# A change to a kernel

A Trainium2 kernel in Tile for eight cores. Each change is traced through the code before it is run; then its result is given, and at the end why.

## The inputs

From the reference program:

~~~python
D_MODEL = 1024
BATCH = 1
SEQ = 512
DEPTH = 2
GRID_W = 64
CTX_LEN = 256
MIX_WIDTH = D_MODEL
RET_WIDTH = MIX_WIDTH // 2
RET_HEADS = 8
RET_HEAD_DIM = RET_WIDTH // RET_HEADS
FOURIER_WIDTH = MIX_WIDTH // 4
FOURIER_GROUPS = 4
CONV_WIDTH = MIX_WIDTH // 4
CONV_GROUPS = 4
CHUNK = 128
ROPE_BASE = 10000.0
FFN_HIDDEN = ((8 * D_MODEL // 3 + 127) // 128) * 128
EPS = 1e-6
Q0 = 0
K0 = Q0 + RET_WIDTH
V0 = K0 + RET_WIDTH
G0 = V0 + RET_WIDTH
F0 = G0 + RET_WIDTH
CB0 = F0 + FOURIER_WIDTH
CC0 = CB0 + CONV_WIDTH
CH0 = CC0 + CONV_WIDTH
IN_WIDTH = CH0 + CONV_WIDTH
kernel_name = 'hybrid_retention_fourier_shortconv_dit'
_drawn_inputs = setup_float32
def setup_float32(seed: int = 0) -> dict:
    key = jax.random.key(0)
    ks = jax.random.split(key, 14)
    f32 = jnp.float32
    def nrm(k, shape, scale):
        return jax.random.normal(k, shape, f32) * scale
    base = np.log(2.0 ** (5.0 + np.arange(RET_HEADS)) - 1.0).astype(np.float32)
    return {
        'x': nrm(ks[0], (BATCH, SEQ, D_MODEL), 1.0),
        'c': nrm(ks[1], (BATCH, D_MODEL), 1.0),
        'ctx': nrm(ks[2], (BATCH, CTX_LEN, D_MODEL), 1.0),
        'c_ctx': nrm(ks[3], (D_MODEL,), 1.0),
        'w_mod': nrm(ks[4], (DEPTH, D_MODEL, 6 * D_MODEL), D_MODEL ** -0.5),
        'b_mod': nrm(ks[5], (DEPTH, 6 * D_MODEL), 0.02),
        'w_in': nrm(ks[6], (DEPTH, D_MODEL, IN_WIDTH), D_MODEL ** -0.5),
        'ret_decay_logit': jnp.asarray(base) + nrm(ks[7], (DEPTH, 2, RET_HEADS), 0.1),
        'mix_conv_w': nrm(ks[8], (DEPTH, 3, CONV_WIDTH), 3 ** -0.5),
        'w_out': nrm(ks[9], (DEPTH, MIX_WIDTH, D_MODEL), MIX_WIDTH ** -0.5),
        'ffn_w_up': nrm(ks[10], (DEPTH, D_MODEL, 2 * FFN_HIDDEN), D_MODEL ** -0.5),
        'ffn_conv_w': nrm(ks[11], (DEPTH, 3, 2 * FFN_HIDDEN), 3 ** -0.5),
        'ffn_w_down': nrm(ks[12], (DEPTH, FFN_HIDDEN, D_MODEL), FFN_HIDDEN ** -0.5),
        'final_norm_g': 1.0 + nrm(ks[13], (D_MODEL,), 0.05),
    }
def setup_float32(seed=0):
    import zlib
    import numpy as np
    out = dict(_drawn_inputs(seed))
    spreads = {}
    factors = {}
    for name, (base, spread) in spreads.items():
        noise = np.random.default_rng([zlib.crc32(name.encode()), seed]).standard_normal(out[name].shape)
        drawn = base * np.exp(spread * noise) if base else spread * noise
        out[name] = __import__('jax').numpy.asarray(drawn.astype(out[name].dtype))
    for name, factor in factors.items():
        out[name] = (out[name] * factor).astype(out[name].dtype)
    return out
def setup_inputs():
    return {k: jnp.asarray(v).astype(jnp.bfloat16) for k, v in setup_float32(0).items()}
~~~

## The kernel

This version passes the check below.

~~~python
import numpy as np
import ml_dtypes
import concourse.bass as bass
from concourse import mybir
F32 = mybir.dt.float32
BF = mybir.dt.bfloat16
ALU = mybir.AluOpType
ACTF = mybir.ActivationFunctionType
AXES = ("core_a", "core_b", "hbm")
GROUPS = [list(range(8))]
EPS = 1e-6
HP = 352
PS = (128, 128, 96)
def input_shard_spec():
    return {
        "c": (None, AXES),
        "c_ctx": (AXES,),
        "w_mod": (None, AXES, None),
        "ret_decay_logit": (None, None, AXES),
        "mix_conv_w": (None, None, AXES),
        "ffn_w_down": (None, AXES, None),
    }
def _bf(a):
    return np.ascontiguousarray(a.astype(ml_dtypes.bfloat16))
def _tables():
    tau = np.arange(256)[:, None].astype(np.float64)
    s = np.arange(256)[None, :].astype(np.float64)
    ae = 2 * np.pi * tau * (2 * s) / 512
    ao = 2 * np.pi * tau * (2 * s + 1) / 512
    dft = np.stack([np.cos(ae), -np.sin(ae), np.cos(ao), -np.sin(ao)], axis=1)
    dft = dft.reshape(2, 128, 4, 256).transpose(1, 0, 2, 3)
    c = np.arange(64)[:, None].astype(np.float64)
    ch = np.zeros((8, 64, 64))
    for r in range(8):
        cp = (r % 2) * 32 + np.arange(32)[None, :]
        ch[r, :, :32] = np.cos(2 * np.pi * c * cp / 64) / 8
        ch[r, :, 32:] = np.sin(2 * np.pi * c * cp / 64) / 8
    t = np.arange(512)
    freq = 10000.0 ** (-np.arange(16) / 16.0)
    ang = np.concatenate([(t // 64)[:, None] * freq, (t % 64)[:, None] * freq], axis=1).T
    cos = np.tile(np.cos(ang), (4, 1))
    sin = np.concatenate([-np.sin(ang), np.sin(ang)] * 2, axis=0)
    rope = np.stack([cos, sin], axis=1)
    perm = np.zeros((128, 128))
    for m in range(128):
        b, d = divmod(m, 64)
        perm[b * 64 + (d + 32) % 64, m] = 1.0
    misc = np.concatenate([np.eye(128), perm], axis=1)
    return _bf(dft), _bf(ch), _bf(rope), _bf(misc)
def kernel(tc, ins, outs):
    nc = tc.nc
    out = outs[0]
    dft_np, ch_np, rope_np, misc_np = _tables()
    dft_d = nc.inline_tensor(dft_np, name="dft_tab")
    ch_d = nc.inline_tensor(ch_np, name="ch_tab")
    rope_d = nc.inline_tensor(rope_np, name="rope_tab")
    misc_d = nc.inline_tensor(misc_np, name="misc_tab")
    pid = nc.sync.partition_id()
    import contextlib
    from concourse.mybir import EngineType as ET
    with contextlib.ExitStack() as es:
        es.enter_context(tc.manual_schedule(engines={ET.PE, ET.DVE, ET.Activation, ET.SP}))
        W = es.enter_context(tc.sbuf_pool(name="w", bufs=1))
        X = es.enter_context(tc.sbuf_pool(name="xch", bufs=1))
        T = es.enter_context(tc.sbuf_pool(name="tmp", bufs=2))
        PM = es.enter_context(tc.psum_pool(name="pm", bufs=4))
        PA = es.enter_context(tc.psum_pool(name="pa", bufs=2))
        PT = es.enter_context(tc.psum_pool(name="pt", bufs=1))
        PJ = es.enter_context(tc.psum_pool(name="pj", bufs=1))
        dma = nc.sync.dma_start
        V = nc.vector
        misc = W.tile([128, 256], BF, name="misc")
        cc_raw = W.tile([128, 2], BF, name="cc_raw")
        xnat = W.tile([128, 1024], BF, name="xnat")
        wmc = {}
        def load_wm(l, c):
            t = X.tile([128, 2048], BF, name=f"wm{l}{c}", tag="wm", bufs=3)
            dma(out=t[:], in_=ins["w_mod"][l, :, c * 2048:(c + 1) * 2048])
            wmc[l, c] = t
        brow = W.tile([96, 128], BF, name="brow")
        dl = W.tile([128, 4], BF, name="dl")
        cwrow = W.tile([6, 2, HP], BF, name="cwrow")
        grow = W.tile([8, 128], BF, name="grow")
        mcw = W.tile([128, 6], BF, name="mcw")
        rope = W.tile([128, 2, 512], BF, name="rope")
        dft = W.tile([128, 2, 4, 256], BF, name="dft")
        chd = W.tile([64, 64], BF, name="chd")
        wi = [W.tile([128, 8, 224], BF, name=f"wi{l}") for l in range(2)]
        wv = [W.tile([128, 8, 192], BF, name=f"wv{l}") for l in range(2)]
        wf = [W.tile([128, 8, 64], BF, name=f"wf{l}") for l in range(2)]
        wo = [W.tile([128, 1024], BF, name=f"wo{l}") for l in range(2)]
        wu = [W.tile([128, 8, 2, HP], BF, name=f"wu{l}") for l in range(2)]
        wd = [W.tile([128, 3, 1024], BF, name=f"wd{l}") for l in range(2)]
        def load_wi(l):
            src = ins["w_in"][l].rearrange("(k p) n -> p k n", p=128)
            dma(out=wf[l][:], in_=src[:, :, bass.ds((pid // 2) * 64 + 2048, 64)])
            for (w_, o, n, base) in ((wi, 0, 64, 0), (wi, 64, 64, 512), (wv, 0, 64, 1024), (wv, 128, 64, 1536)):
                dma(out=w_[l][:, :, o:o + n], in_=src[:, :, bass.ds(pid * 64 + base, n)])
            for (o, base) in ((192, 2304), (128, 2560), (160, 2816)):
                dma(out=wi[l][:, :, o:o + 32], in_=src[:, :, bass.ds(pid * 32 + base, 32)])
        def load_wo(l):
            dma(out=wo[l][0:64, :], in_=ins["w_out"][l, bass.ds(pid * 64, 64), :])
            dma(out=wo[l][96:128, :], in_=ins["w_out"][l, bass.ds(pid * 32 + 512, 32), :])
            dma(out=wo[l][64:96, :], in_=ins["w_out"][l, bass.ds(pid * 32 + 768, 32), :])
        def load_ffn(l):
            src = ins["ffn_w_up"][l].rearrange("(k p) n -> p k n", p=128)
            for k in range(0, 8, 4):
                dma(out=wu[l][:, k:k + 4, 0, :], in_=src[:, k:k + 4, bass.ds(pid * HP, HP)])
                dma(out=wu[l][:, k:k + 4, 1, :], in_=src[:, k:k + 4, bass.ds(pid * HP + 2816, HP)])
            for k in range(3):
                dma(out=wd[l][:PS[k], k, :], in_=ins["ffn_w_down"][l, 128 * k:128 * k + PS[k], :])
        nc.scalar.dma_start(out=cc_raw[:, 0:1], in_=ins["c"].rearrange("o p -> p o"))
        nc.scalar.dma_start(out=cc_raw[:, 1:2], in_=ins["c_ctx"].rearrange("(p o) -> p o", o=1))
        dma(out=xnat[0:32, :], in_=ins["ctx"][0, bass.ds(pid * 32, 32), :])
        dma(out=xnat[32:64, :], in_=ins["x"][0, bass.ds(pid * 32, 32), :])
        dma(out=xnat[64:96, :], in_=ins["x"][0, bass.ds(pid * 32 + 256, 32), :])
        load_wm(0, 0)
        dma(out=misc[:], in_=misc_d[:, :])
        dma(out=brow[:], in_=ins["b_mod"].rearrange("l (t c) -> (l t) c", c=128))
        dma(out=dl[:], in_=ins["ret_decay_logit"].rearrange("l d o -> o (l d)").broadcast_to([128, 4]))
        dma(out=chd[:], in_=ch_d[bass.ds(pid, 1), :, :].rearrange("o a b -> (o a) b"))
        load_wi(0)
        dma(out=mcw[0:32, :], in_=ins["mix_conv_w"].rearrange("l t c -> c (l t)"))
        ident = misc[:, 0:128]
        perm = misc[:, 128:256]
        def ag(dst, src, pat, stream):
            with tc.collective(replica_groups=GROUPS, shared_outs=[dst], sems=1, stream=stream) as cc:
                (r,) = cc.sems
                inc = cc.remote_dma_broadcast_einops(dst, src, remote_sem=r, repeat=pat)
                cc.wait_inc(r, inc, acquire=[dst])
        def ag2(dst, src, stream):
            with tc.collective(replica_groups=GROUPS, shared_outs=[dst[:]], sems=1, stream=stream) as cc:
                (r,) = cc.sems
                inc = cc.remote_dma_broadcast_einops(dst[:], src, remote_sem=r, repeat="R (p f) c -> S (R p) f c",
                                                     sizes={"f": 2})
                cc.wait_inc(r, inc, acquire=[dst[:]])
        def a2a(dst, src, stream):
            with tc.collective(replica_groups=GROUPS, shared_outs=[dst], sems=1, stream=stream) as cc:
                (r,) = cc.sems
                inc = cc.remote_dma_broadcast_einops(dst, src, remote_sem=r, rearrange="R p S f -> S p R f")
                cc.wait_inc(r, inc, acquire=[dst])
        BN = "CAB"
        I32 = mybir.dt.int32
        C0, C1, C2 = 0.63541677, -0.04858394, 0.00166861
        SV = float(np.sqrt(C2 * 2.0 ** -64))
        QA = C1 * 2.0 ** -64 / SV
        QB = C0 * 2.0 ** -64
        def neg_rsqrt(src, n, rows=128):
            xe = T.tile([rows, n], F32, name="rq_x", tag=f"rq_x{n}")
            t = T.tile([rows, n], F32, name="rq_t", tag=f"rq_t{n}")
            w = T.tile([rows, n], F32, name="rq_w", tag=f"rq_w{n}")
            r = T.tile([rows, n], F32, name="rq_r", tag=f"rq_r{n}", bufs=3)
            V.tensor_scalar(out=xe[:], in0=src, scalar1=EPS, scalar2=None, op0=ALU.add)
            V.tensor_scalar(out=t[:].bitcast(I32), in0=xe[:].bitcast(I32), scalar1=1, scalar2=-1,
                            op0=ALU.logical_shift_right, op1=ALU.bitwise_xor)
            V.scalar_tensor_tensor(out=w[:], in0=t[:], scalar=2.0 ** -64, in1=t[:], op0=ALU.mult, op1=ALU.mult)
            V.scalar_tensor_tensor(out=w[:], in0=w[:], scalar=SV * 2.0 ** -64, in1=xe[:], op0=ALU.mult, op1=ALU.mult)
            V.scalar_tensor_tensor(out=w[:], in0=w[:], scalar=QA, in1=w[:], op0=ALU.add, op1=ALU.mult)
            V.scalar_tensor_tensor(out=r[:], in0=w[:], scalar=QB, in1=t[:], op0=ALU.add, op1=ALU.mult)
            return r
        ones = W.tile([128, 128], BF, name="ones")
        V.memset(ones[:], 1.0 / 1024)
        lnb = W.tile([128, 1], F32, name="lnb")
        V.memset(lnb[:], float(np.log(0.125)))
        warm_ = W.tile([128, 512], BF, name="warm")
        V.memset(warm_[:], 0.0)
        dmy = W.tile([128, 1], F32, name="dmy")
        nc.scalar.activation(dmy[:], lnb[:], ACTF.Silu)
        cs = W.tile([128, 2], BF, name="cs")
        nc.scalar.activation(cs[:], cc_raw[:], ACTF.Silu)
        pj = PJ.tile([128, 512], F32, name="pj")
        def warm(n):
            for _ in range(n):
                nc.tensor.matmul(pj[:], lhsT=warm_[:, 0:128], rhs=warm_[:], start=True, stop=True)
        nb = W.tile([128, 96], F32, name="nb")
        mod = [W.tile([128, 48, 2], F32, name=f"mod{l}") for l in range(2)]
        mrc = {}
        def mods_send(l, t0, t1, stream):
            n = t1 - t0
            pm_ = PT.tile([128, n, 2], F32, name="pmod", tag="pt")
            for j in range(n):
                nc.tensor.matmul(pm_[:, j, :], lhsT=wmc[l, (t0 + j) // 16][:, ((t0 + j) % 16) * 128:((t0 + j) % 16 + 1) * 128],
                                 rhs=cs[:], start=True, stop=True)
            snd = X.tile([128, n * 2], F32, name=f"ms{l}_{t0}")
            rcv = X.tile([128, 8, n * 2], F32, name=f"mr{n}", tag="mr")
            V.tensor_copy(snd[:], pm_[:].rearrange("p a b -> p (a b)"))
            ag(rcv[:], snd[:], "R p f -> S p R f", stream)
            mrc[l, t0] = rcv
        def mods_recv(l, t0, t1):
            n = t1 - t0
            m = mod[l][:, t0:t1, :]
            V.tensor_reduce(out=m.rearrange("p a b -> p (a b)"), in_=mrc[l, t0][:].rearrange("p r f -> p f r"),
                            axis=mybir.AxisListType.X, op=ALU.add)
            V.tensor_tensor(out=m, in0=nb[:, l * 48 + t0:l * 48 + t1].unsqueeze(2).to_broadcast([128, n, 2]), in1=m,
                            op=ALU.subtract)
        sqn = T.tile([96, 1024], F32, name="sqn", bufs=1)
        msn = T.tile([96, 1], F32, name="msn", bufs=1)
        nc.scalar.activation(sqn[:], xnat[0:96, :], ACTF.Square, scale=1.0 / 32, accum_out=msn[:])
        rn = neg_rsqrt(msn[:], 1, 96)
        xh = T.tile([96, 1024], BF, name="xh", bufs=1)
        V.tensor_scalar(out=xh[:], in0=xnat[0:96, :], scalar1=rn[:], scalar2=None, op0=ALU.mult)
        mods_send(0, 0, 16, "M")
        def bt(ap):
            return ap.unsqueeze(2).to_broadcast([128, 8, 32])
        def bk(ap):
            return ap.unsqueeze(1).to_broadcast([128, 8, 32])
        ptx = PM.tile([128, 8, 96], BF, name="ptx", tag="mm")
        for k in range(8):
            nc.tensor.transpose(ptx[:, k, :], xh[:, k * 128:(k + 1) * 128], ident[0:96, 0:96])
        xg = []
        for b in range(3):
            hs = X.tile([128, 8, 32], BF, name=f"hs{b}")
            if b == 1:
                nc.scalar.copy(hs[:], ptx[:, :, 32 * b:32 * b + 32])
            else:
                V.tensor_copy(hs[:], ptx[:, :, 32 * b:32 * b + 32])
            hb = X.tile([128, 8, 8, 32], BF, name=f"h{b}")
            ag(hb[:], hs[:], "R p a b -> S p R a b", BN[b])
            xg.append(hb)
        xall = W.tile([128, 3, 8, 32], F32, name="xall")
        xr = [xall[:, b] for b in range(3)]
        def load_xr():
            p = PM.tile([128, 8, 96], BF, name="ptr", tag="mm")
            for k in range(8):
                nc.tensor.transpose(p[:, k, :], xnat[0:96, k * 128:(k + 1) * 128], ident[0:96, 0:96])
            V.tensor_copy(xall[:].rearrange("p b k t -> p k b t"), p[:].rearrange("p k (b t) -> p k b t", b=3))
        z = W.tile([128, 4], F32, name="dz")
        za = W.tile([128, 4], F32, name="dza")
        ld = W.tile([128, 4], F32, name="ld")
        V.tensor_scalar(out=z[:], in0=dl[:], scalar1=0.0, scalar2=None, op0=ALU.min)
        V.scalar_tensor_tensor(out=za[:], in0=z[:], scalar=2.0, in1=dl[:], op0=ALU.mult, op1=ALU.subtract)
        nc.scalar.activation(za[:], za[:], ACTF.Exp)
        nc.scalar.activation(za[:], za[:], ACTF.Ln, bias=1.0)
        V.tensor_tensor(out=ld[:], in0=z[:], in1=za[:], op=ALU.subtract)
        nl = W.tile([128, 4], F32, name="nl")
        V.tensor_scalar(out=nl[:], in0=ld[:], scalar1=-1.0, scalar2=None, op0=ALU.mult)
        eb_ = W.tile([128, 4], F32, name="eb_")
        for l in range(2):
            V.tensor_scalar(out=eb_[:, 2 * l:2 * l + 1], in0=ld[:, 2 * l:2 * l + 1], scalar1=512.0, scalar2=lnb[:],
                            op0=ALU.mult, op1=ALU.add)
            V.tensor_scalar(out=eb_[:, 2 * l + 1:2 * l + 2], in0=ld[:, 2 * l + 1:2 * l + 2], scalar1=256.0,
                            scalar2=lnb[:], op0=ALU.mult, op1=ALU.add)
        pb = PT.tile([128, 96], BF, name="pb", tag="pt")
        nc.tensor.transpose(pb[:], brow[:], ident[0:96, 0:96])
        V.tensor_scalar(out=nb[:], in0=pb[:], scalar1=-1.0, scalar2=None, op0=ALU.mult)
        nbv = nb[:].rearrange("p (l s t) -> p l s t", l=2, s=6)
        for s_ in (1, 4):
            V.tensor_scalar(out=nbv[:, :, s_, :], in0=nbv[:, :, s_, :], scalar1=-1.0, scalar2=None, op0=ALU.add)
        NU = 896
        dif = X.tile([128, NU], F32, name="dif", tag="wm", bufs=3)
        nc.gpsimd.iota(dif[:], pattern=[[1, NU]], base=-384, channel_multiplier=-1,
                       allow_small_or_imprecise_dtypes=True)
        Gm = [W.tile([128, NU], BF, name=f"G{l}") for l in range(2)]
        Gc = [W.tile([128, 640], BF, name=f"Gc{l}") for l in range(2)]
        def mask_act(l):
            lf, nlb = ld[:, 2 * l:2 * l + 1], nl[:, 2 * l + 1:2 * l + 2]
            a = X.tile([128, NU], F32, name="ma", tag="wm", bufs=3)
            e1 = X.tile([128, 640], F32, name="e1")
            e2 = X.tile([128, 640], F32, name="e2")
            nc.scalar.activation(a[:], dif[:], ACTF.Copy, scale=lf)
            nc.scalar.activation(e1[:], dif[:, 0:640], ACTF.Exp, bias=eb_[:, 2 * l:2 * l + 1], scale=lf)
            nc.scalar.activation(e2[:], dif[:, 0:640], ACTF.Exp, bias=eb_[:, 2 * l + 1:2 * l + 2], scale=nlb)
            return a, e1, e2
        def mask_min(l, m):
            V.scalar_tensor_tensor(out=m[0][:], in0=dif[:], scalar=nl[:, 2 * l + 1:2 * l + 2], in1=m[0][:],
                                   op0=ALU.mult, op1=ALU.min)
            nc.scalar.activation(Gm[l][:], m[0][:], ACTF.Exp, bias=lnb[:])
        def mask_fin(l, m):
            V.tensor_tensor(out=Gc[l][:], in0=m[1][:], in1=m[2][:], op=ALU.add)
            V.scalar_tensor_tensor(out=Gm[l][:, 384:512], in0=ident, scalar=0.125, in1=Gm[l][:, 384:512],
                                   op0=ALU.mult, op1=ALU.add)
        mk0 = mask_act(0)
        def prep_wi(l):
            wfT = T.tile([64, 8, 128], BF, name="wfT", bufs=1)
            p1 = PM.tile([64, 8, 128], BF, name="pwf", tag="mm")
            for k in range(8):
                nc.tensor.transpose(p1[:, k, :], wf[l][:, k, :], ident)
            V.tensor_copy(wfT[:, 0:4], p1[:, 0:4])
            nc.scalar.copy(wfT[:, 4:8], p1[:, 4:8])
            p2 = PM.tile([128, 8, 64], F32, name="mm", tag="mm")
            for k in range(8):
                nc.tensor.matmul(p2[:, k, :], lhsT=wfT[:, k, :], rhs=chd[:], start=True, stop=True)
            V.tensor_copy(wv[l][:, :, 64:128], p2[:])
        hbuf = {}
        def modulate(b):
            s = 0 if b > 0 else 1
            hm = X.tile([128, 8, 256], BF, name=f"hm{b}", tag=f"rc{b}")
            for k in range(8):
                V.tensor_scalar(out=hm[:, k, :].rearrange("p (r t) -> p r t", r=8), in0=xg[b][:, :, k, :],
                                scalar1=mod[0][:, 8 + k, s:s + 1], scalar2=mod[0][:, k, s:s + 1],
                                op0=ALU.mult, op1=ALU.subtract)
            hbuf[b] = hm[:].rearrange("p k t -> p k t")
        def gate(ap):
            V.memset(ap, 0.0)
        def loads0():
            gate(rope[0:1, 0, 0:1])
            dma(out=rope[:], in_=rope_d[:, :, :])
            dma(out=dft[:], in_=dft_d[:, :, :, :])
            load_wo(0)
            load_wm(0, 1)
            load_wm(0, 2)
            cwsrc = ins["ffn_conv_w"].rearrange("l t c -> (l t) c")
            dma(out=cwrow[:, 0, :], in_=cwsrc[:, bass.ds(pid * HP, HP)])
            dma(out=cwrow[:, 1, :], in_=cwsrc[:, bass.ds(pid * HP + 2816, HP)])
            load_ffn(0)
        mcwf = W.tile([128, 6], F32, name="mcwf")
        dg = W.tile([128, 6, 32], BF, name="dg")
        nc.gpsimd.tensor_copy(mcwf[0:32, :], mcw[0:32, :])
        for j in range(6):
            nc.gpsimd.tensor_scalar(out=dg[0:32, j, :], in0=ident[0:32, 0:32], scalar1=mcwf[0:32, j:j + 1],
                                    scalar2=None, op0=ALU.mult)
        rbuf, upre = {}, {}
        def red(b, mod_sc=None):
            s = 0 if b > 0 else 1
            ps = PA.tile([128, 8, 32], F32, name="psum_r", tag="pa")
            rc = rbuf[b]
            for r in range(8):
                nc.tensor.matmul(ps[:].rearrange("p a b -> p (a b)"), lhsT=ident, rhs=rc[:, r, :],
                                 start=(r == 0), stop=(r == 7))
            V.tensor_tensor(out=xr[b], in0=xr[b], in1=ps[:], op=ALU.subtract)
            sq = T.tile([128, 8, 32], BF, name="sq", bufs=3)
            nc.scalar.activation(sq[:], xr[b], ACTF.Square)
            u = T.tile([128, 8, 32], F32, name="upre", bufs=3)
            V.tensor_tensor(out=u[:], in0=xr[b], in1=bt(mod_sc(s)), op=ALU.mult)
            upre[b] = (sq, u)
        def sc_of(l, which):
            o = 24 * which + 8
            return lambda s: mod[l][:, o:o + 8, s]
        def stat(b):
            sq, u = upre[b]
            ps = PT.tile([128, 32], F32, name="pn", tag="pt")
            for k in range(8):
                nc.tensor.matmul(ps[:], lhsT=ones[:], rhs=sq[:, k, :], start=(k == 0), stop=(k == 7))
            return neg_rsqrt(ps[:], 32), u
        def nrm(b, l, which):
            s = 0 if b > 0 else 1
            rs, u = stat(b)
            h1 = T.tile([128, 8, 32], F32, name="h1")
            hs = X.tile([128, 32, 8] if which == 0 else [128, 8, 32], BF, name=f"hs{b}")
            hv = hs[:].rearrange("p t k -> p k t") if which == 0 else hs[:]
            V.tensor_tensor(out=h1[:], in0=u[:], in1=bk(rs[:]), op=ALU.mult)
            o = 24 * which
            V.tensor_tensor(out=hv, in0=h1[:], in1=bt(mod[l][:, o:o + 8, s]), op=ALU.subtract)
            if which == 0:
                hb = X.tile([128, 8, 32, 8], BF, name=f"h{b}")
                hbuf[b] = hb[:].rearrange("p r t k -> p k (r t)")
            else:
                hb = X.tile([128, 8, 8, 32], BF, name=f"h{b}")
                hbuf[b] = hb[:].rearrange("p r k t -> p k r t")
            ag(hb[:], hs[:], "R p a b -> S p R a b", BN[b])
        def proj_send(b, l, goff, lhs_fn, rhs_fn, nk):
            s = 0 if b > 0 else 1
            snd = X.tile([128, 8, 8, 32], BF, name=f"sd{b}")
            pss = []
            kg = [range(nk)] if nk < 3 else [range(nk - 1), [nk - 1]]
            for g, ks in enumerate(kg):
                for d in range(0, 8, 2):
                    if g == 0:
                        pss.append(PM.tile([128, 2, 256], F32, name="mm", tag="mm"))
                    ps = pss[d // 2]
                    for i in range(2):
                        for k in ks:
                            nc.tensor.matmul(ps[:, i, :], lhsT=lhs_fn(k, d + i), rhs=rhs_fn(k),
                                             start=(k == 0 and (nk == 1 or i == 0)),
                                             stop=(k == nk - 1 and (nk == 1 or i == 1)))
                    if g == len(kg) - 1:
                        for i in range(2):
                            o_ = snd[:, :, d + i, :]
                            i_ = ps[:, i, :].rearrange("p (s t) -> p s t", s=8)
                            g_ = mod[l][:, goff + d + i, s:s + 1]
                            if i:
                                V.tensor_scalar(out=o_, in0=i_, scalar1=g_, scalar2=None, op0=ALU.mult)
                            else:
                                nc.scalar.activation(o_, i_, ACTF.Copy, scale=g_)
            rc = X.tile([128, 8, 256], BF, name=f"rc{b}")
            a2a(rc[:], snd[:].rearrange("p s d t -> p s (d t)"), BN[b])
            rbuf[b] = rc
        NB = (256, 512)
        qT = [W.tile([64, n], BF, name=f"qT{i}") for i, n in enumerate(NB)]
        kT = W.tile([64, 768], BF, name="kT")
        vf = W.tile([128, 6, 128], BF, name="vf")
        sg = W.tile([128, 6, 64], BF, name="sg")
        ccb = W.tile([96, 768], BF, name="ccb")
        zp = [W.tile([32, n + 2], BF, name=f"zp{i}") for i, n in enumerate(NB)]
        for i, n in enumerate(NB):
            nc.gpsimd.memset(zp[i][:, 0:1], 0.0)
            nc.gpsimd.memset(zp[i][:, n + 1:n + 2], 0.0)
        y = [W.tile([128, n], BF, name=f"y{i}") for i, n in enumerate(NB)]
        def hk(b, k):
            return hbuf[b][:, k]
        def inproj(b, l, kv_only=False):
            c0 = 256 * b
            ps = PM.tile([128, 256], F32, name="mm", tag="mm")
            for k in range(8):
                nc.tensor.matmul(ps[:], lhsT=wi[l][:, k, 0:128], rhs=hk(b, k), start=(k == 0), stop=(k == 7))
            if b == 0:
                if not kv_only:
                    nc.scalar.copy(qT[0][:, :], ps[0:64, :])
                V.tensor_copy(kT[:, 0:256], ps[64:128, :])
            else:
                x0 = 256 * (b - 1)
                qk = T.tile([128, 256], BF, name="qk")
                nc.scalar.copy(qk[:], ps[:])
            if not kv_only:
                pc = PM.tile([96, 256], F32, name="mm", tag="mm")
                for k in range(8):
                    nc.tensor.matmul(pc[:], lhsT=wi[l][:, k, 128:224], rhs=hk(b, k), start=(k == 0), stop=(k == 7))
            if b > 0:
                pr = PA.tile([128, 256], F32, name="prope", tag="pa")
                nc.tensor.matmul(pr[:], lhsT=perm, rhs=qk[:], start=True, stop=True)
                ra = T.tile([128, 256], BF, name="ra")
                rb = T.tile([128, 256], BF, name="rb")
                V.tensor_tensor(out=ra[:], in0=qk[:], in1=rope[:, 0, x0:x0 + 256], op=ALU.mult)
                V.tensor_tensor(out=rb[:], in0=pr[:], in1=rope[:, 1, x0:x0 + 256], op=ALU.mult)
                V.tensor_tensor(out=qT[1][:, x0:x0 + 256], in0=ra[0:64, :], in1=rb[0:64, :], op=ALU.add)
                V.tensor_tensor(out=kT[:, c0:c0 + 256], in0=ra[64:128, :], in1=rb[64:128, :], op=ALU.add)
            if not kv_only:
                nc.scalar.copy(ccb[0:32, c0:c0 + 256], pc[0:32, :])
                nc.scalar.copy(ccb[64:96, c0:c0 + 256], pc[64:96, :])
                i, z0 = (0, 0) if b == 0 else (1, 256 * (b - 1))
                V.tensor_tensor(out=zp[i][:, 1 + z0:1 + z0 + 256], in0=pc[32:64, :],
                                in1=ccb[0:32, c0:c0 + 256], op=ALU.mult)
            nv = 64 if kv_only else 192
            pv = PM.tile([128, 2, 192], F32, name="mm", tag="mm")
            for j in range(2):
                for k in range(8):
                    nc.tensor.matmul(pv[:, j, 0:nv], lhsT=hbuf[b][:, k, 128 * j:128 * j + 128], rhs=wv[l][:, k, 0:nv],
                                     start=(k == 0), stop=(k == 7))
            nn = min(nv, 128)
            V.tensor_copy(vf[:, 2 * b:2 * b + 2, 0:nn], pv[:, :, 0:nn])
            if not kv_only:
                nc.scalar.activation(sg[:, 2 * b:2 * b + 2, :], pv[:, :, 128:192], ACTF.Silu)
        sts = {}
        def score(i, l, j):
            n = NB[i]
            ps = PM.tile([128, n], F32, name="mm", tag="mm")
            nc.tensor.matmul(ps[:], lhsT=kT[:, 128 * j:128 * j + 128], rhs=qT[i][:, :], start=True, stop=True)
            jt = j if i == 0 else j - 2
            if i == 1 and j < 2:
                g = Gc[l][:, 128 - 128 * j:128 - 128 * j + n]
            else:
                g = Gm[l][:, 384 - 128 * jt:384 - 128 * jt + n]
            st = T.tile([128, n], BF, name="st", tag=f"st{i}", bufs=6 if i else 2)
            V.tensor_tensor(out=st[:], in0=ps[:], in1=g, op=ALU.mult)
            sts[i, j] = st
        po_, pg_, rr_ = {}, {}, {}
        def ov(i, tiles):
            nt = NB[i] // 128
            po = PA.tile([128, nt, 64], F32, name="po", tag="pa")
            for t in range(nt):
                for jj, j in enumerate(tiles):
                    nc.tensor.matmul(po[:, t, :], lhsT=sts[i, j][:, 128 * t:128 * t + 128], rhs=vf[:, j, 0:64],
                                     start=(jj == 0), stop=(jj == len(tiles) - 1))
            po_[i] = po
        def head_norm(i):
            nt = NB[i] // 128
            t0 = 0 if i == 0 else 2
            po = po_[i]
            osq = T.tile([128, nt, 64], F32, name="osq", tag=f"osq{i}", bufs=1)
            nc.scalar.activation(osq[:], po[:], ACTF.Square, scale=0.125)
            pg = T.tile([128, nt, 64], BF, name="pg", tag=f"pg{i}", bufs=1)
            V.tensor_tensor(out=pg[:], in0=po[:], in1=sg[:, t0:t0 + nt, :], op=ALU.mult)
            ms = T.tile([128, nt], F32, name="ms", tag=f"ms{i}")
            V.tensor_reduce(out=ms[:], in_=osq[:], axis=mybir.AxisListType.X, op=ALU.add)
            rr = neg_rsqrt(ms[:], nt)
            yn = T.tile([128, nt, 64], BF, name="yn", tag=f"yn{i}", bufs=1)
            V.tensor_tensor(out=yn[:], in0=pg[:], in1=rr[:].unsqueeze(2).to_broadcast([128, nt, 64]), op=ALU.mult)
            rr_[i] = yn
        def head_out(i):
            nt = NB[i] // 128
            py = PM.tile([64, nt, 128], BF, name="mm", tag="mm")
            for t in range(nt):
                nc.tensor.transpose(py[:, t, :], rr_[i][:, t, :], ident)
            nc.scalar.mul(y[i][0:64, :], py[:].rearrange("p a b -> p (a b)"), -1.0)
        def mconv(i, l):
            n = NB[i]
            c0 = 0 if i == 0 else 256
            pc = PA.tile([128, n], F32, name="pcv", tag="pa")
            for t in range(3):
                nc.tensor.matmul(pc[64:96, :], lhsT=dg[0:32, 3 * l + t, :], rhs=zp[i][:, t:t + n],
                                 start=(t == 0), stop=(t == 2), tile_position=(0, 64))
            V.tensor_tensor(out=y[i][64:96, :], in0=pc[64:96, :], in1=ccb[64:96, c0:c0 + n], op=ALU.mult)
        def four(i):
            if i == 0:
                pf = PA.tile([128, 256], F32, name="pf", tag="pa")
                for k in range(4):
                    kt, cs_ = divmod(k, 2)
                    nc.tensor.matmul(pf[96:128, :], lhsT=vf[:, kt, 64 + 32 * cs_:96 + 32 * cs_], rhs=dft[:, kt, cs_, :],
                                     start=(k == 0), stop=(k == 3), tile_position=(0, 96))
                nc.scalar.mul(y[0][96:128, :], pf[96:128, :], 1.0 / 16)
            else:
                fs = T.tile([128, 2, 2, 64], BF, name="fs", bufs=1)
                V.tensor_tensor(out=fs[:, 0], in0=vf[:, 2:4, 64:128], in1=vf[:, 4:6, 64:128], op=ALU.add)
                V.tensor_tensor(out=fs[:, 1], in0=vf[:, 2:4, 64:128], in1=vf[:, 4:6, 64:128], op=ALU.subtract)
                pf = PA.tile([128, 2, 256], F32, name="pf", tag="pa")
                for eo in range(2):
                    for k in range(4):
                        kt, cs_ = divmod(k, 2)
                        nc.tensor.matmul(pf[96:128, eo, :], lhsT=fs[:, eo, kt, 32 * cs_:32 * cs_ + 32],
                                         rhs=dft[:, kt, 2 * eo + cs_, :], start=(k == 0), stop=(k == 3),
                                         tile_position=(0, 96))
                nc.scalar.mul(y[1][96:128, :].rearrange("p (s e) -> p e s", e=2), pf[96:128, :, :], 512.0 ** -0.5)
        def wout(b, l):
            i, z0 = (0, 0) if b == 0 else (1, 256 * (b - 1))
            proj_send(b, l, 16, lambda k, d: wo[l][:, d * 128:d * 128 + 128], lambda k: y[i][:, z0:z0 + 256], 1)
        cw = W.tile([128, 3, 2, 6], F32, name="cw")
        def prep_cw():
            for k in range(3):
                pc = PT.tile([128, 2, 6], BF, name="pcw", tag="pt")
                for v in range(2):
                    nc.tensor.transpose(pc[:PS[k], v, :], cwrow[:, v, 128 * k:128 * k + PS[k]], ident[0:6, 0:6])
                V.tensor_copy(cw[:PS[k], k], pc[:PS[k]])
        ub = [W.tile([128, 3, 2, n + 2], BF, name=f"ub{i}") for i, n in enumerate(NB)]
        for i, n in enumerate(NB):
            nc.gpsimd.memset(ub[i][:, :, :, 0:1], 0.0)
            nc.gpsimd.memset(ub[i][:, :, :, n + 1:n + 2], 0.0)
        aT = [W.tile([128, 3, n], BF, name=f"aT{i}") for i, n in enumerate(NB)]
        def up(b, l, p):
            i, z0 = (0, 0) if b == 0 else (1, 256 * (b - 1))
            m = PS[p]
            ps = PM.tile([128, 2, 256], F32, name="mm", tag="mm")
            for v in range(2):
                for k in range(8):
                    nc.tensor.matmul(ps[:m, v, :], lhsT=wu[l][:, k, v, 128 * p:128 * p + m], rhs=hk(b, k),
                                     start=(k == 0), stop=(k == 7))
            nc.scalar.copy(ub[i][:m, p, :, 1 + z0:1 + z0 + 256], ps[:m])
        def fconv(b, l, p):
            i = 0 if b == 0 else 1
            t0, t1 = ((0, 256), (0, 255), (255, 512))[b]
            n = t1 - t0
            m = PS[p]
            cv = T.tile([128, 2, 258], BF, name="cv")
            sl = T.tile([128, 258], BF, name="sl")
            for v in (1, 0):
                u = ub[i][:m, p, v, :]
                c_ = cw[:m, p, v, 3 * l:3 * l + 3]
                V.tensor_scalar(out=cv[:m, v, 0:n], in0=u[:, t0 + 1:t1 + 1], scalar1=c_[:, 1:2], scalar2=None, op0=ALU.mult)
                for t in (0, 2):
                    V.scalar_tensor_tensor(out=cv[:m, v, 0:n], in0=u[:, t0 + t:t1 + t], scalar=c_[:, t:t + 1],
                                           in1=cv[:m, v, 0:n], op0=ALU.mult, op1=ALU.add)
                if v:
                    nc.scalar.activation(sl[:m, 0:n], cv[:m, 1, 0:n], ACTF.Silu)
            V.tensor_tensor(out=aT[i][:m, p, t0:t1], in0=cv[:m, 0, 0:n], in1=sl[:m, 0:n], op=ALU.mult)
        def down(b, l):
            i, z0 = (0, 0) if b == 0 else (1, 256 * (b - 1))
            proj_send(b, l, 40, lambda k, d: wd[l][:PS[k], k, d * 128:d * 128 + 128],
                      lambda k: aT[i][:PS[k], k, z0:z0 + 256], 3)
        prep_wi(0)
        mods_recv(0, 0, 16)
        modulate(0)
        loads0()
        mask_min(0, mk0)
        modulate(1)
        inproj(0, 0)
        modulate(2)
        inproj(1, 0)
        mask_fin(0, mk0)
        inproj(2, 0)
        for j in (2, 3, 4, 5):
            score(1, 0, j)
        mconv(1, 0)
        score(1, 0, 0)
        score(1, 0, 1)
        four(1)
        prep_cw()
        load_xr()
        mods_send(0, 16, 48, "M")
        ov(1, (2, 3, 4, 5, 0, 1))
        head_norm(1)
        score(0, 0, 0)
        score(0, 0, 1)
        mconv(0, 0)
        four(0)
        mods_recv(0, 16, 48)
        head_out(1)
        wout(1, 0)
        ov(0, (0, 1))
        wout(2, 0)
        head_norm(0)
        mk1 = mask_act(1)
        red(1, sc_of(0, 1))
        head_out(0)
        nrm(1, 0, 1)
        red(2, sc_of(0, 1))
        wout(0, 0)
        nrm(2, 0, 1)
        mask_min(1, mk1)
        red(0, sc_of(0, 1))
        nrm(0, 0, 1)
        mask_fin(1, mk1)
        def ffn_chain(units, l, hooks=None):
            prev = None
            for n_, u in enumerate(units):
                up(u[0], l, u[1])
                if prev:
                    fconv(prev[0], l, prev[1])
                prev = u
                for f in (hooks or {}).get(n_, ()):
                    f()
            fconv(prev[0], l, prev[1])
        def loads1():
            gate(wi[1][0:1, 0, 0:1])
            gate(wf[1][0:1, 0, 0:1])
            for h in range(3):
                load_wm(1, h)
            load_wi(1)
            load_wo(1)
            load_ffn(1)
            dma(out=grow[:], in_=ins["final_norm_g"].rearrange("(t c) -> t c", c=128))
        AB = [(b, p) for b in (1, 2) for p in range(3)]
        ffn_chain(AB, 0, {0: (loads1,)})
        mods_send(1, 0, 48, "M")
        down(1, 0)
        down(2, 0)
        mods_recv(1, 0, 48)
        red(1, sc_of(1, 0))
        prep_wi(1)
        nrm(1, 1, 0)
        up(0, 0, 0)
        red(2, sc_of(1, 0))
        fconv(0, 0, 0)
        up(0, 0, 1)
        nrm(2, 1, 0)
        fconv(0, 0, 1)
        up(0, 0, 2)
        fconv(0, 0, 2)
        down(0, 0)
        inproj(1, 1)
        red(0, sc_of(1, 0))
        inproj(2, 1)
        nrm(0, 1, 0)
        for j in (2, 3, 4, 5):
            score(1, 1, j)
        mconv(1, 1)
        four(1)
        inproj(0, 1, kv_only=True)
        score(1, 1, 0)
        score(1, 1, 1)
        ov(1, (2, 3, 4, 5, 0, 1))
        head_norm(1)
        head_out(1)
        wout(1, 1)
        wout(2, 1)
        red(1, sc_of(1, 1))
        nrm(1, 1, 1)
        red(2, sc_of(1, 1))
        nrm(2, 1, 1)
        gT = W.tile([128, 8], F32, name="gT")
        pgt = PT.tile([128, 8], BF, name="pg", tag="pt")
        nc.tensor.transpose(pgt[:], grow[:], ident[0:8, 0:8])
        V.tensor_scalar(out=gT[:], in0=pgt[:], scalar1=-1.0, scalar2=None, op0=ALU.mult)
        ffn_chain(AB, 1)
        down(1, 1)
        down(2, 1)
        for b in (1, 2):
            red(b, lambda s: gT[:, :])
            rs, u = stat(b)
            hf = T.tile([128, 8, 32], BF, name="hf")
            V.tensor_tensor(out=hf[:], in0=u[:], in1=bk(rs[:]), op=ALU.mult)
            fn = X.tile([32, 1024], BF, name=f"fn{b}", tag=f"sd{b}")
            pf = PM.tile([32, 8, 128], BF, name="mm", tag="mm")
            for k in range(8):
                nc.tensor.transpose(pf[:, k, :], hf[:, k, :], ident)
            V.tensor_copy(fn[:, 0:512], pf[:, 0:4].rearrange("p a b -> p (a b)"))
            nc.scalar.copy(fn[:, 512:1024], pf[:, 4:8].rearrange("p a b -> p (a b)"))
            fr = X.tile([128, 2, 1024], BF, name=f"fr{b}", tag="wm", bufs=3)
            ag2(fr, fn[:], BN[b])
            r0 = 256 * (b - 1)
            dma(out=out[0, r0:r0 + 256, :].rearrange("(p f) d -> p f d", f=2), in_=fr[:])
~~~

## The check

Each version is built for the chip and then run in the instruction-level simulator with its race detector on. The run must end, and the outputs must be finite and agree with the reference within bounds. A version can fail by a data race, a semaphore race, a deadlock, NaN or inf, wrong values, a read of memory that it has not written, or a refusal by the build. The simulator fills memory that was never written with NaN and refuses most reads of bytes that still belong to an earlier tile. Tile gives a tile its slot at its first write; tiles of one tag take their slots in the order in which the code first writes them, while other ready work may be reordered; a deadlock over slots is found when the kernel is built.

## Change 1, to the kernel above

~~~diff
--- before.py
+++ after.py
@@ -102,12 +102,12 @@
             dma(out=wo[l][0:64, :], in_=ins["w_out"][l, bass.ds(pid * 64, 64), :])
             dma(out=wo[l][96:128, :], in_=ins["w_out"][l, bass.ds(pid * 32 + 512, 32), :])
             dma(out=wo[l][64:96, :], in_=ins["w_out"][l, bass.ds(pid * 32 + 768, 32), :])
-        def load_ffn(l):
+        def load_ffn(l, part):
             src = ins["ffn_w_up"][l].rearrange("(k p) n -> p k n", p=128)
-            for k in range(0, 8, 4):
+            for k in range(0, 8, 4) if part == 0 else ():
                 dma(out=wu[l][:, k:k + 4, 0, :], in_=src[:, k:k + 4, bass.ds(pid * HP, HP)])
                 dma(out=wu[l][:, k:k + 4, 1, :], in_=src[:, k:k + 4, bass.ds(pid * HP + 2816, HP)])
-            for k in range(3):
+            for k in range(3) if part else ():
                 dma(out=wd[l][:PS[k], k, :], in_=ins["ffn_w_down"][l, 128 * k:128 * k + PS[k], :])
         nc.scalar.dma_start(out=cc_raw[:, 0:1], in_=ins["c"].rearrange("o p -> p o"))
         nc.scalar.dma_start(out=cc_raw[:, 1:2], in_=ins["c_ctx"].rearrange("(p o) -> p o", o=1))
@@ -231,15 +231,18 @@
         V.scalar_tensor_tensor(out=za[:], in0=z[:], scalar=2.0, in1=dl[:], op0=ALU.mult, op1=ALU.subtract)
         nc.scalar.activation(za[:], za[:], ACTF.Exp)
         nc.scalar.activation(za[:], za[:], ACTF.Ln, bias=1.0)
-        V.tensor_tensor(out=ld[:], in0=z[:], in1=za[:], op=ALU.subtract)
         nl = W.tile([128, 4], F32, name="nl")
-        V.tensor_scalar(out=nl[:], in0=ld[:], scalar1=-1.0, scalar2=None, op0=ALU.mult)
         eb_ = W.tile([128, 4], F32, name="eb_")
-        for l in range(2):
-            V.tensor_scalar(out=eb_[:, 2 * l:2 * l + 1], in0=ld[:, 2 * l:2 * l + 1], scalar1=512.0, scalar2=lnb[:],
-                            op0=ALU.mult, op1=ALU.add)
-            V.tensor_scalar(out=eb_[:, 2 * l + 1:2 * l + 2], in0=ld[:, 2 * l + 1:2 * l + 2], scalar1=256.0,
-                            scalar2=lnb[:], op0=ALU.mult, op1=ALU.add)
+        lsum = W.tile([128, 2], F32, name="lsum")
+        def decay_scalars():
+            V.tensor_tensor(out=ld[:], in0=z[:], in1=za[:], op=ALU.subtract)
+            V.tensor_scalar(out=nl[:], in0=ld[:], scalar1=-1.0, scalar2=None, op0=ALU.mult)
+            V.tensor_tensor(out=lsum[:], in0=ld[:, 0:4:2], in1=ld[:, 1:4:2], op=ALU.add)
+            for l in range(2):
+                V.tensor_scalar(out=eb_[:, 2 * l:2 * l + 1], in0=ld[:, 2 * l:2 * l + 1], scalar1=512.0,
+                                scalar2=lnb[:], op0=ALU.mult, op1=ALU.add)
+                V.tensor_scalar(out=eb_[:, 2 * l + 1:2 * l + 2], in0=ld[:, 2 * l + 1:2 * l + 2], scalar1=256.0,
+                                scalar2=lnb[:], op0=ALU.mult, op1=ALU.add)
         pb = PT.tile([128, 96], BF, name="pb", tag="pt")
         nc.tensor.transpose(pb[:], brow[:], ident[0:96, 0:96])
         V.tensor_scalar(out=nb[:], in0=pb[:], scalar1=-1.0, scalar2=None, op0=ALU.mult)
@@ -255,28 +258,27 @@
         def mask_act(l):
             lf, nlb = ld[:, 2 * l:2 * l + 1], nl[:, 2 * l + 1:2 * l + 2]
             a = X.tile([128, NU], F32, name="ma", tag="wm", bufs=3)
-            e1 = X.tile([128, 640], F32, name="e1")
-            e2 = X.tile([128, 640], F32, name="e2")
-            nc.scalar.activation(a[:], dif[:], ACTF.Copy, scale=lf)
+            e1 = X.tile([128, 640], F32, name="e1", tag="sd0" if l == 0 else "sd2")
+            e2 = X.tile([128, 640], F32, name="e2", tag="sd1" if l == 0 else "fq")
+            bq = X.tile([128, NU], F32, name="mb", tag="mb")
+            nc.scalar.activation(a[:], dif[:], ACTF.Copy, scale=nlb)
+            nc.gpsimd.tensor_scalar(out=bq[:], in0=dif[:], scalar1=0.0, scalar2=lsum[:, l:l + 1], op0=ALU.max, op1=ALU.mult)
+            nc.gpsimd.tensor_tensor(out=a[:], in0=a[:], in1=bq[:], op=ALU.add)
             nc.scalar.activation(e1[:], dif[:, 0:640], ACTF.Exp, bias=eb_[:, 2 * l:2 * l + 1], scale=lf)
             nc.scalar.activation(e2[:], dif[:, 0:640], ACTF.Exp, bias=eb_[:, 2 * l + 1:2 * l + 2], scale=nlb)
-            return a, e1, e2
-        def mask_min(l, m):
-            V.scalar_tensor_tensor(out=m[0][:], in0=dif[:], scalar=nl[:, 2 * l + 1:2 * l + 2], in1=m[0][:],
-                                   op0=ALU.mult, op1=ALU.min)
-            nc.scalar.activation(Gm[l][:], m[0][:], ACTF.Exp, bias=lnb[:])
-        def mask_fin(l, m):
-            V.tensor_tensor(out=Gc[l][:], in0=m[1][:], in1=m[2][:], op=ALU.add)
+            nc.gpsimd.tensor_tensor(out=Gc[l][:], in0=e1[:], in1=e2[:], op=ALU.add)
+            return a
+        def mask_exp(l, a):
+            nc.scalar.activation(Gm[l][:], a[:], ACTF.Exp, bias=lnb[:])
             V.scalar_tensor_tensor(out=Gm[l][:, 384:512], in0=ident, scalar=0.125, in1=Gm[l][:, 384:512],
                                    op0=ALU.mult, op1=ALU.add)
-        mk0 = mask_act(0)
         def prep_wi(l):
             wfT = T.tile([64, 8, 128], BF, name="wfT", bufs=1)
             p1 = PM.tile([64, 8, 128], BF, name="pwf", tag="mm")
             for k in range(8):
                 nc.tensor.transpose(p1[:, k, :], wf[l][:, k, :], ident)
             V.tensor_copy(wfT[:, 0:4], p1[:, 0:4])
-            nc.scalar.copy(wfT[:, 4:8], p1[:, 4:8])
+            V.tensor_copy(wfT[:, 4:8], p1[:, 4:8])
             p2 = PM.tile([128, 8, 64], F32, name="mm", tag="mm")
             for k in range(8):
                 nc.tensor.matmul(p2[:, k, :], lhsT=wfT[:, k, :], rhs=chd[:], start=True, stop=True)
@@ -297,12 +299,14 @@
             dma(out=rope[:], in_=rope_d[:, :, :])
             dma(out=dft[:], in_=dft_d[:, :, :, :])
             load_wo(0)
-            load_wm(0, 1)
-            load_wm(0, 2)
             cwsrc = ins["ffn_conv_w"].rearrange("l t c -> (l t) c")
             dma(out=cwrow[:, 0, :], in_=cwsrc[:, bass.ds(pid * HP, HP)])
             dma(out=cwrow[:, 1, :], in_=cwsrc[:, bass.ds(pid * HP + 2816, HP)])
-            load_ffn(0)
+        def loads0b():
+            load_ffn(0, 0)
+            load_wm(0, 1)
+            load_wm(0, 2)
+            load_ffn(0, 1)
         mcwf = W.tile([128, 6], F32, name="mcwf")
         dg = W.tile([128, 6, 32], BF, name="dg")
         nc.gpsimd.tensor_copy(mcwf[0:32, :], mcw[0:32, :])
@@ -321,7 +325,7 @@
             sq = T.tile([128, 8, 32], BF, name="sq", bufs=3)
             nc.scalar.activation(sq[:], xr[b], ACTF.Square)
             u = T.tile([128, 8, 32], F32, name="upre", bufs=3)
-            V.tensor_tensor(out=u[:], in0=xr[b], in1=bt(mod_sc(s)), op=ALU.mult)
+            nc.gpsimd.tensor_tensor(out=u[:], in0=xr[b], in1=bt(mod_sc(s)), op=ALU.mult)
             upre[b] = (sq, u)
         def sc_of(l, which):
             o = 24 * which + 8
@@ -378,7 +382,7 @@
         NB = (256, 512)
         qT = [W.tile([64, n], BF, name=f"qT{i}") for i, n in enumerate(NB)]
         kT = W.tile([64, 768], BF, name="kT")
-        vf = W.tile([128, 6, 128], BF, name="vf")
+        vf = W.tile([128, 6, 192], BF, name="vf")
         sg = W.tile([128, 6, 64], BF, name="sg")
         ccb = W.tile([96, 768], BF, name="ccb")
         zp = [W.tile([32, n + 2], BF, name=f"zp{i}") for i, n in enumerate(NB)]
@@ -426,10 +430,10 @@
                 for k in range(8):
                     nc.tensor.matmul(pv[:, j, 0:nv], lhsT=hbuf[b][:, k, 128 * j:128 * j + 128], rhs=wv[l][:, k, 0:nv],
                                      start=(k == 0), stop=(k == 7))
-            nn = min(nv, 128)
-            V.tensor_copy(vf[:, 2 * b:2 * b + 2, 0:nn], pv[:, :, 0:nn])
-            if not kv_only:
-                nc.scalar.activation(sg[:, 2 * b:2 * b + 2, :], pv[:, :, 128:192], ACTF.Silu)
+            V.tensor_copy(vf[:, 2 * b:2 * b + 2, 0:nv], pv[:, :, 0:nv])
+        def gates(i):
+            t0, nt = ((0, 2), (2, 4))[i]
+            nc.scalar.activation(sg[:, t0:t0 + nt, :], vf[:, t0:t0 + nt, 128:192], ACTF.Silu)
         sts = {}
         def score(i, l, j):
             n = NB[i]
@@ -444,14 +448,16 @@
             V.tensor_tensor(out=st[:], in0=ps[:], in1=g, op=ALU.mult)
             sts[i, j] = st
         po_, pg_, rr_ = {}, {}, {}
-        def ov(i, tiles):
+        def ov(i, tiles, first, last):
             nt = NB[i] // 128
-            po = PA.tile([128, nt, 64], F32, name="po", tag="pa")
-            for t in range(nt):
-                for jj, j in enumerate(tiles):
+            if first:
+                po_[i] = PA.tile([128, nt, 64], F32, name="po", tag="pa")
+            po = po_[i]
+            for jj, j in enumerate(tiles):
+                for t in range(nt):
                     nc.tensor.matmul(po[:, t, :], lhsT=sts[i, j][:, 128 * t:128 * t + 128], rhs=vf[:, j, 0:64],
-                                     start=(jj == 0), stop=(jj == len(tiles) - 1))
-            po_[i] = po
+                                     start=(first and jj == 0 and t == 0),
+                                     stop=(last and jj == len(tiles) - 1 and t == nt - 1))
         def head_norm(i):
             nt = NB[i] // 128
             t0 = 0 if i == 0 else 2
@@ -479,6 +485,10 @@
             for t in range(3):
                 nc.tensor.matmul(pc[64:96, :], lhsT=dg[0:32, 3 * l + t, :], rhs=zp[i][:, t:t + n],
                                  start=(t == 0), stop=(t == 2), tile_position=(0, 64))
+            return pc
+        def mconv_out(i, pc):
+            n = NB[i]
+            c0 = 0 if i == 0 else 256
             V.tensor_tensor(out=y[i][64:96, :], in0=pc[64:96, :], in1=ccb[64:96, c0:c0 + n], op=ALU.mult)
         def four(i):
             if i == 0:
@@ -490,8 +500,8 @@
                 nc.scalar.mul(y[0][96:128, :], pf[96:128, :], 1.0 / 16)
             else:
                 fs = T.tile([128, 2, 2, 64], BF, name="fs", bufs=1)
-                V.tensor_tensor(out=fs[:, 0], in0=vf[:, 2:4, 64:128], in1=vf[:, 4:6, 64:128], op=ALU.add)
-                V.tensor_tensor(out=fs[:, 1], in0=vf[:, 2:4, 64:128], in1=vf[:, 4:6, 64:128], op=ALU.subtract)
+                nc.gpsimd.tensor_tensor(out=fs[:, 0], in0=vf[:, 2:4, 64:128], in1=vf[:, 4:6, 64:128], op=ALU.add)
+                nc.gpsimd.tensor_tensor(out=fs[:, 1], in0=vf[:, 2:4, 64:128], in1=vf[:, 4:6, 64:128], op=ALU.subtract)
                 pf = PA.tile([128, 2, 256], F32, name="pf", tag="pa")
                 for eo in range(2):
                     for k in range(4):
@@ -546,48 +556,57 @@
             proj_send(b, l, 40, lambda k, d: wd[l][:PS[k], k, d * 128:d * 128 + 128],
                       lambda k: aT[i][:PS[k], k, z0:z0 + 256], 3)
         prep_wi(0)
+        warm(6)
         mods_recv(0, 0, 16)
         modulate(0)
         loads0()
-        mask_min(0, mk0)
+        decay_scalars()
+        ma0 = mask_act(0)
         modulate(1)
         inproj(0, 0)
         modulate(2)
+        ma1 = mask_act(1)
+        loads0b()
         inproj(1, 0)
-        mask_fin(0, mk0)
+        mask_exp(0, ma0)
+        mask_exp(1, ma1)
         inproj(2, 0)
         for j in (2, 3, 4, 5):
             score(1, 0, j)
-        mconv(1, 0)
+        pcx = mconv(1, 0)
+        gates(1)
+        ov(1, (2,), True, False)
         score(1, 0, 0)
+        ov(1, (3,), False, False)
         score(1, 0, 1)
         four(1)
-        prep_cw()
+        ov(1, (4, 5, 0, 1), False, True)
+        mconv_out(1, pcx)
         load_xr()
+        head_norm(1)
         mods_send(0, 16, 48, "M")
-        ov(1, (2, 3, 4, 5, 0, 1))
-        head_norm(1)
+        gates(0)
         score(0, 0, 0)
         score(0, 0, 1)
-        mconv(0, 0)
+        pcc = mconv(0, 0)
         four(0)
+        mconv_out(0, pcc)
+        prep_cw()
+        head_out(1)
         mods_recv(0, 16, 48)
-        head_out(1)
         wout(1, 0)
-        ov(0, (0, 1))
+        ov(0, (0, 1), True, True)
         wout(2, 0)
         head_norm(0)
-        mk1 = mask_act(1)
+        warm(2)
         red(1, sc_of(0, 1))
         head_out(0)
+        warm(2)
         nrm(1, 0, 1)
+        wout(0, 0)
         red(2, sc_of(0, 1))
-        wout(0, 0)
+        warm(4)
         nrm(2, 0, 1)
-        mask_min(1, mk1)
-        red(0, sc_of(0, 1))
-        nrm(0, 0, 1)
-        mask_fin(1, mk1)
         def ffn_chain(units, l, hooks=None):
             prev = None
             for n_, u in enumerate(units):
@@ -605,10 +624,11 @@
                 load_wm(1, h)
             load_wi(1)
             load_wo(1)
-            load_ffn(1)
+            load_ffn(1, 0)
+            load_ffn(1, 1)
             dma(out=grow[:], in_=ins["final_norm_g"].rearrange("(t c) -> t c", c=128))
         AB = [(b, p) for b in (1, 2) for p in range(3)]
-        ffn_chain(AB, 0, {0: (loads1,)})
+        ffn_chain(AB, 0, {0: (loads1, lambda: red(0, sc_of(0, 1))), 1: (lambda: nrm(0, 0, 1),)})
         mods_send(1, 0, 48, "M")
         down(1, 0)
         down(2, 0)
@@ -629,26 +649,36 @@
         red(0, sc_of(1, 0))
         inproj(2, 1)
         nrm(0, 1, 0)
+        gates(1)
         for j in (2, 3, 4, 5):
             score(1, 1, j)
-        mconv(1, 1)
+        pcx = mconv(1, 1)
+        ov(1, (2, 3), True, False)
         four(1)
+        mconv_out(1, pcx)
+        ov(1, (4, 5), False, False)
+        warm(4)
         inproj(0, 1, kv_only=True)
         score(1, 1, 0)
         score(1, 1, 1)
-        ov(1, (2, 3, 4, 5, 0, 1))
+        ov(1, (0, 1), False, True)
         head_norm(1)
+        warm(8)
         head_out(1)
         wout(1, 1)
         wout(2, 1)
+        warm(3)
         red(1, sc_of(1, 1))
+        warm(3)
         nrm(1, 1, 1)
         red(2, sc_of(1, 1))
+        warm(4)
         nrm(2, 1, 1)
         gT = W.tile([128, 8], F32, name="gT")
         pgt = PT.tile([128, 8], BF, name="pg", tag="pt")
         nc.tensor.transpose(pgt[:], grow[:], ident[0:8, 0:8])
         V.tensor_scalar(out=gT[:], in0=pgt[:], scalar1=-1.0, scalar2=None, op0=ALU.mult)
+        warm(8)
         ffn_chain(AB, 1)
         down(1, 1)
         down(2, 1)
~~~

### Trace

1. Hunks in diff order.
   - `load_ffn(l, part)`: splits the `wu` and `wd` loads.
   - `decay_scalars()`: takes in the `ld`, `nl` and `eb_` writes and adds `lsum` [128,2].
   - `mask_act`/`mask_exp`: `e1`/`e2` move to tags `sd0`/`sd1` (l=0) and `sd2`/`fq` (l=1). A new tag `mb` appears, Pool gets work, and `mask_min`/`mask_fin` go.
   - `prep_wi`: one copy goes from Activation to DVE.
   - `loads0b`: later DMAs, among them `wm01` and `wm02`.
   - `red`: the `u` product goes to Pool.
   - `vf` widens to 192 columns, and `gates` fills `sg`.
   - `ov`: split calls, with one start per PSUM tile.
   - `mconv`/`mconv_out`: the `pa` tile lives longer.
   - `four(1)`: `fs` goes to Pool.
   - Main sequence: reordered, with `warm` calls and hooks for `red(0)` and `nrm(0)`.

2. `load_ffn`: `range(0, 8, 4) if part == 0 else ()` gives k=0,4 for part 0; part 1 gives k=0,1,2. Layer 0 calls both parts in `loads0b`, and layer 1 calls both in `loads1`. Every byte of `wu` and `wd` that was loaded before is still loaded.

3. Are the decay values written before they are read? `decay_scalars()` precedes `ma0 = mask_act(0)`. Its inputs `z` and `za` are produced earlier, as before. `ld` columns are (l d), so `ld[:, 0:4:2]` holds the forward pair and `ld[:, 1:4:2]` the backward pair; `lsum[:, l]` is lf+lb.

4. Mask algebra. Now a = -lb·d + max(d,0)·(lf+lb). For d=100 this is lf·100; for d=-100 it is 100·lb; at d=0 it is 0. The old `min` of lf·d and -lb·d gives the same, both logs being negative. |d| is at most about 511 and the logs are near 1/32 or smaller, so fp32 cancellation is negligible. The diagonal addition of 0.125 follows in `mask_exp`. `Gc` is the same sum, now on Pool.

5. Are the Pool operands legal? `dif`, `lsum`, `a`, `bq`, `e1`, `e2`, `xr[b]`, `mod`, `gT`, `vf` and `fs` are all SBUF. The Trainium skill's PSUM page forbids Pool any PSUM operand; `red` keeps its `ps[:]` subtraction on `V`, so that rule holds. Pool neighbours `bq` then `a+bq` work partition by partition, so each core reads what it wrote itself, and the operands are tiles whose dependencies Tile tracks.

6. Slots of `wm` (three). First writes in code order: `wm00` slot 0, `dif` slot 1, `ma0` slot 2, `ma1`, `wm01`, `wm02`.
   - `ma1` needs slot 0, freed by the `mods_send(0, 0, 16)` matmuls.
   - `wm01` needs `dif`, whose last readers are in `mask_act(1)`, issued before `loads0b`.
   - `wm02` needs `ma0` (or `ma1`), freed by `mask_exp` on Activation after `inproj(1, 0)`.

   Could SP's stall on `wm02` hold up `inproj(1, 0)`? That needs `wi[0]`, `wv[0]`, `rope` and the gathered `xg[1]`; the loads among these are queued earlier. Of layer 0's loads, behind the stall sits only `load_ffn(0, 1)`, needed at `down`. No cycle. In layer 1, `wm10` to `wm12` follow the `mods_send(0, 16, 48)` reads.

7. Borrowed tags. `e1`/`e2` are 2560 bytes, inside the 4096 of `sd0`, `sd1` and `sd2`. All are last read by the Pool add into `Gc`, written in code before any `wout`. `mb` has one slot; the second `bq` waits for the first `a+bq`, which waits on nothing later. That closes.

8. SBUF growth: `mb` 3584 + `fq` 2560 + `vf` 768 + `lsum` 8, less the two old 2560-byte tags, is about 1.8 KB. The tiles total roughly 197 KB per partition (W 102, X 61, T 34) against about 213 KB usable, so space holds.

9. `ov` flags. `po` for i=1 is [128,4,64] F32, 1024 bytes, in its own bank. First trip j=2, t=0: start set. The PSUM page of the Trainium skill says such a matmul clears the bits of the whole bank over the written quadrants; M=128 covers all four. So t=1,2,3 at j=2 find clear bits and overwrite; a middle trip j=4, t=2 adds; the last, j=1, t=3, carries stop. No second start lands in that bank before `head_norm`. Layer 1 calls (2,3), (4,5), (0,1) with first and last once each; `ov(0, (0, 1), True, True)` also fits.

10. `pa` has two slots: does `four(1)` lock up? `mconv(1, 0)` holds `pcx`, `ov(1, (2,), True, False)` opens `po`, and `four(1)` wants a third tile, `pf`, while `mconv_out(1, pcx)` stands later in the code. PE stalls at `pf` until `pcx` is read. The reader is on DVE, behind the six `st` products. Those need score matmuls, all issued on PE before `four`. It also needs `ccb`, copied in `inproj`. Does it need `four`? It writes `y[1][64:96]`, while `four` writes `y[1][96:128]`: disjoint partitions. The `fs` operations left DVE, so nothing of `four` is in front of it. Other engines' ready work proceeds, DVE frees `pcx`, and `pf` takes the slot. The cycle does not form.

11. Layer 1: `pcx`, `po`, `pf` again. DVE has `st` 2 to 5, then `mconv_out`; the same chain ends. `inproj(0, 1, kv_only=True)` has b=0, so no `prope` tile is asked for while `po` is open. Layer 0's second group (`pcc`, `pf`) comes after `head_norm(1)` has freed `po`.

12. `gates`. `vf` columns 128:192 are written with nv=192 for all three blocks in layer 0, before `gates(1)` and `gates(0)`. In layer 1 `gates(1)` reads t=2..5 after `inproj(2, 1)`; block 0 is kv only and `gates(0)` is not called. The extra bf16 rounding before Silu is small. `head_norm` reads `sg` after `gates` in each case.

13. `warm`: `pj` is one bank; PM 4 + PA 2 + PT 1 + PJ 1 = 8. `warm_` is memset early. `pj` is written only by PE and never read, so no value depends on it.

14. Reordering. `wout(0, 0)` still follows `head_out(0)`, `four(0)` and `mconv_out(0, pcc)`. `mods_recv(0, 16, 48)` precedes the first `wout`. `prep_cw` precedes the first `fconv`; its `pt` slot is freed by the `snd` copy already issued. `red(0)` runs in hook 0 and `nrm(0, 0, 1)` in hook 1, both before `up(0, 0, 0)`. Both use `mod[0]`; `mods_recv(1, 0, 48)` writes `mod[1]`. The `upre` slots (three) cover the pending blocks. The collective's internals are left out; every core issues the same order and each block keeps its own stream.

15. Weighing. No definite fault was found. The riskiest new access is `four(1)` claiming a `pa` slot while `pcx` and `po` live; `V.tensor_tensor(out=y[i][64:96, :], in0=pc[64:96, :], ...)` in `mconv_out` closes it, since it depends on nothing in `four`. The residue is a slot deadlock if the builder were stricter than stated. The forecast is a pass.

Verdict before the run: it passes the check (chance of passing: 86 in 100).

### Result

The version passed the check.

## Why change 1 passed

A near version deadlocked:

~~~text
concourse.bass_interp.DeadlockException: Deadlock detected!
Tile rc1_746 (needed by I-747, InstRemoteDMABroadcastHostgenTriggerAnt from kernel.py::138) is waiting for a slot of tag 'rc1' (without tag= or offset=, a tile's tag is its name) of pool 'xch' (bufs=1); all of that tag's slots are held by hm1_378.
Tile mb_440 (needed by I-442, InstTensorScalarPtr from kernel.py::265) is waiting for a slot of tag 'mb' (without tag= or offset=, a tile's tag is its name) of pool 'xch' (bufs=1); all of that tag's slots are held by mb_371.
[cut]
~~~

From that version to this one:

~~~diff
--- before.py
+++ after.py
@@ -103,10 +103,10 @@
             dma(out=wo[l][96:128, :], in_=ins["w_out"][l, bass.ds(pid * 32 + 512, 32), :])
             dma(out=wo[l][64:96, :], in_=ins["w_out"][l, bass.ds(pid * 32 + 768, 32), :])
-        def load_ffn(l):
+        def load_ffn(l, part):
             src = ins["ffn_w_up"][l].rearrange("(k p) n -> p k n", p=128)
-            for k in range(0, 8, 4):
+            for k in range(0, 8, 4) if part == 0 else ():
                 dma(out=wu[l][:, k:k + 4, 0, :], in_=src[:, k:k + 4, bass.ds(pid * HP, HP)])
                 dma(out=wu[l][:, k:k + 4, 1, :], in_=src[:, k:k + 4, bass.ds(pid * HP + 2816, HP)])
-            for k in range(3):
+            for k in range(3) if part else ():
                 dma(out=wd[l][:PS[k], k, :], in_=ins["ffn_w_down"][l, 128 * k:128 * k + PS[k], :])
         nc.scalar.dma_start(out=cc_raw[:, 0:1], in_=ins["c"].rearrange("o p -> p o"))
@@ -303,7 +303,9 @@
             dma(out=cwrow[:, 0, :], in_=cwsrc[:, bass.ds(pid * HP, HP)])
             dma(out=cwrow[:, 1, :], in_=cwsrc[:, bass.ds(pid * HP + 2816, HP)])
+        def loads0b():
+            load_ffn(0, 0)
             load_wm(0, 1)
             load_wm(0, 2)
-            load_ffn(0)
+            load_ffn(0, 1)
         mcwf = W.tile([128, 6], F32, name="mcwf")
         dg = W.tile([128, 6, 32], BF, name="dg")
@@ -565,4 +567,5 @@
         modulate(2)
         ma1 = mask_act(1)
+        loads0b()
         inproj(1, 0)
         mask_exp(0, ma0)
@@ -622,5 +625,6 @@
             load_wi(1)
             load_wo(1)
-            load_ffn(1)
+            load_ffn(1, 0)
+            load_ffn(1, 1)
             dma(out=grow[:], in_=ins["final_norm_g"].rearrange("(t c) -> t c", c=128))
         AB = [(b, p) for b in (1, 2) for p in range(3)]
~~~

The riskiest place is tag `wm` of pool `xch`: three slots, and tiles of one tag get slots in the order in which the code first writes them. Here that order is `wm00`, `dif`, `ma0`, `ma1`, `wm01`, `wm02`. `ma0` finds the third slot free, `ma1` takes the slot that the first `mods_send` frees, and `loads0b()` stands after `ma1 = mask_act(1)`. `wm01` then waits only for mask work, and `wm02` for a `mask_exp`.

The near version had both loads inside `loads0`, before `mask_act(0)`: `wm00`, `dif`, `wm01`, `wm02`, `ma0`. `dif`, `wm01` and `wm02` fill the tag. `dif` is read to the end of `mask_act(1)`; the two weights are read only by `mods_send(0, 16, 48)`, which PE reaches after `inproj(1, 0)`. `ma0` waits for ever, and with it Activation's manual order, where `qk` of `inproj(1, 0)` comes later.

The printed part names consequences: `mb_371` is held because its reader adds into `ma0`, and `hm1_378` likely because `inproj(1, 0)` cannot finish. The line for `wm` itself is likely in the cut part. The original kernel also loaded both in `loads0`, protected by `mk0 = mask_act(0)` above that call. The slot rule is from the check's text; the order is from the code.

On a chip. No chip run of this version is shown, and a pass in the simulator leaves that open.

The trace in hindsight. Step 6 decided it: it listed the `wm` tiles in order of first write and closed each wait, which is the place where the near version deadlocked. Step 7 closed the one slot of `mb`, which the message names. Step 15 ranked the `pa` slots of `four(1)` as riskiest instead; the pass settles that doubt for the build. Recounted: 1800 bytes of growth, about 197 KB of tiles, 8 PSUM banks. Step 14 left the collective's internals open; its streams and order rest on what is printed.

To carry over. When a scratch tile shares a slot tag with prefetched weights and the mask work moves later, list that tag's tiles in order of first write, and check that no weight whose reader comes late takes the slot before the scratch tile.
